# A change to a kernel

A Trainium2 kernel in Tile. Each change is traced through the code before it is run; then its result is given, and at the end why.

## The inputs

From the reference program:

~~~python
D_MODEL = 2048
BATCH = 1
SEQ = 256
DEPTH = 2
HEAD_DIM = 128
ROPE_THETA = 10000.0
Q_BLK = 128
NSA_HEADS = 8
NSA_KV_HEADS = 2
NSA_GROUP = NSA_HEADS // NSA_KV_HEADS
CMP_LEN = 32
CMP_STRIDE = 16
SEL_LEN = 64
SEL_TOPK = 16
WIN = 512
SEL_FORCE = 1.0e4
SB_HEADS = 8
DIFF_HEADS = 8
LAMBDA_STD = 0.1
N_EVEN = (DEPTH + 1) // 2
N_ODD = DEPTH // 2
DEEPNORM_ALPHA = (2.0 * DEPTH) ** 0.25
DEEPNORM_BETA = (8.0 * DEPTH) ** -0.25
LN_EPS = 1e-5
RMS_EPS = 1e-5
A_Q = NSA_HEADS * HEAD_DIM
A_KV = NSA_KV_HEADS * HEAD_DIM
A_GATES = 3 * NSA_HEADS
B_W = SB_HEADS * HEAD_DIM
EVEN_SIZES = (A_Q, A_KV, A_KV, A_KV, A_KV, A_KV, A_KV, A_GATES, A_Q, B_W, B_W, B_W, B_W)
EVEN_IN = A_Q + 6 * A_KV + A_GATES + A_Q + 4 * B_W
EVEN_OUT = A_Q + B_W
C_W = DIFF_HEADS * 2 * HEAD_DIM
ODD_SIZES = (C_W, C_W, C_W, C_W)
ODD_IN = 4 * C_W
ODD_OUT = C_W
kernel_name = 'hybrid_nsa_stickbreak_diffattn_deepnorm'
_drawn_inputs = setup_inputs
def setup_inputs(seed: int = 0) -> dict:
    key = jax.random.key(seed)
    k = jax.random.split(key, 24)
    nrm = lambda kk, shape, sc: jax.random.normal(kk, shape, jnp.float32) * sc
    d = HEAD_DIM
    return {
        'x': nrm(k[0], (BATCH, SEQ, D_MODEL), 1.0),
        'ev_w_in': nrm(k[1], (N_EVEN, D_MODEL, EVEN_IN), D_MODEL ** -0.5),
        'ev_pe_k': nrm(k[2], (N_EVEN, CMP_LEN, d), 0.1),
        'ev_pe_v': nrm(k[3], (N_EVEN, CMP_LEN, d), 0.1),
        'ev_w1_k': nrm(k[4], (N_EVEN, CMP_LEN * d, d), (CMP_LEN * d) ** -0.5),
        'ev_w2_k': nrm(k[5], (N_EVEN, d, d), d ** -0.5),
        'ev_w1_v': nrm(k[6], (N_EVEN, CMP_LEN * d, d), (CMP_LEN * d) ** -0.5),
        'ev_w2_v': nrm(k[7], (N_EVEN, d, d), d ** -0.5),
        'ev_w_out': nrm(k[8], (N_EVEN, EVEN_OUT, D_MODEL), EVEN_OUT ** -0.5 * DEEPNORM_BETA),
        'ev_ln_g': 1.0 + nrm(k[9], (N_EVEN, D_MODEL), 0.02),
        'ev_ln_b': nrm(k[10], (N_EVEN, D_MODEL), 0.02),
        'od_w_in': nrm(k[11], (N_ODD, D_MODEL, ODD_IN), D_MODEL ** -0.5),
        'od_lq1': nrm(k[12], (N_ODD, d), LAMBDA_STD),
        'od_lk1': nrm(k[13], (N_ODD, d), LAMBDA_STD),
        'od_lq2': nrm(k[14], (N_ODD, d), LAMBDA_STD),
        'od_lk2': nrm(k[15], (N_ODD, d), LAMBDA_STD),
        'od_gn_g': 1.0 + nrm(k[16], (N_ODD, DIFF_HEADS * 2 * d), 0.02),
        'od_w_out': nrm(k[17], (N_ODD, ODD_OUT, D_MODEL), ODD_OUT ** -0.5 * DEEPNORM_BETA),
        'od_ln_g': 1.0 + nrm(k[18], (N_ODD, D_MODEL), 0.02),
        'od_ln_b': nrm(k[19], (N_ODD, D_MODEL), 0.02),
    }
def setup_inputs(seed=0):
    import zlib
    import numpy as np
    out = dict(_drawn_inputs(seed))
    spreads = {}
    factors = {'ev_pe_k': 8.0,
     'ev_pe_v': 8.0,
     'ev_w1_k': 7.295,
     'ev_w2_k': 7.713,
     'ev_ln_g': 2.714,
     'od_lq1': 3.571,
     'od_lk1': 3.935,
     'od_lq2': 5.347,
     'od_lk2': 5.36,
     'od_gn_g': 8.0,
     'od_ln_g': 2.843,
     'od_ln_b': 2.913}
    for name, (base, spread) in spreads.items():
        noise = np.random.default_rng([zlib.crc32(name.encode()), seed]).standard_normal(out[name].shape)
        drawn = base * np.exp(spread * noise) if base else spread * noise
        out[name] = __import__('jax').numpy.asarray(drawn.astype(out[name].dtype))
    for name, factor in factors.items():
        out[name] = (out[name] * factor).astype(out[name].dtype)
    return out
~~~

## The kernel

This version passes the check below.

~~~python
import math
from contextlib import ExitStack
import numpy as np
import concourse.bass as bass
import concourse.tile as tile
from concourse import mybir
from concourse._compat import with_exitstack
F32 = mybir.dt.float32
F32R = mybir.dt.float32r
AF = mybir.ActivationFunctionType
ALU = mybir.AluOpType
P = 128
SEQ = 256
DM = 2048
NK = DM // P
HD = 128
NT = SEQ // P
SCALE = HD ** -0.5
BIG = 1.0e30
ALPHA = 4.0 ** 0.25
LN_EPS = 1e-5
RMS_EPS = 1e-5
LAMBDA_INIT = 0.8 - 0.6 * math.exp(-0.3)
NCMP = 15
N_WARM = 9
_SIZES = (1024, 256, 256, 256, 256, 256, 256, 24, 1024, 1024, 1024, 1024, 1024)
_NAMES = ("qa", "kc", "vc", "ks", "vs", "kw", "vw", "ga", "gate_a", "qb", "kb", "vb", "gate_b")
_OFF = dict(zip(_NAMES, np.cumsum((0,) + _SIZES[:-1]).tolist()))
EV_WS = (["kc", "vc", "ks", "kw"], "qa", "qb", "kb", "gate_a", "gate_b")
EV_XS_W = 390
_CW = (("cosq", 256), ("sinq", 256), ("cosk", 256), ("sink", 256), ("mpos", 256), ("mneg", 256),
       ("mcmp", 30), ("rowv", 2), ("ident", 128))
_CO = {}
_o = 0
for _n, _w in _CW:
    _CO[_n] = (_o, _w)
    _o += _w
NCST = _o
def _constants():
    pos = np.arange(SEQ, dtype=np.float32)
    inv = np.float32(10000.0) ** (-np.arange(0, HD, 2, dtype=np.float32) / np.float32(HD))
    ang = (pos[:, None] * inv[None, :]).astype(np.float32)
    cos = np.cos(ang).T.astype(np.float32)
    sin = np.sin(ang).T.astype(np.float32)
    c = np.zeros((P, NCST), np.float32)
    def put(name, a):
        o, w = _CO[name]
        c[:, o:o + w] = a
    cc = np.concatenate([cos, cos], 0)
    ss = np.concatenate([sin, -sin], 0)
    put("cosq", cc * np.float32(-SCALE))
    put("sinq", ss * np.float32(-SCALE))
    put("cosk", cc)
    put("sink", ss)
    q = np.arange(P)[:, None]
    k = np.arange(P)[None, :]
    z = np.zeros((P, P), np.float32)
    put("mpos", np.concatenate([z, np.where(k > q, BIG, 0.0)], 1))
    put("mneg", np.concatenate([z, np.where(k >= q, -BIG, 0.0)], 1))
    t = np.arange(SEQ).reshape(NT, P).T[:, :, None]
    n = np.arange(NCMP)[None, None, :]
    put("mcmp", np.where(16 * n + 31 > t, BIG, 0.0).reshape(P, 30))
    put("rowv", np.where(t[:, :, 0] >= 31, 1.0, 0.0))
    put("ident", np.eye(P))
    return c
@with_exitstack
def hybrid_trunk(ctx: ExitStack, tc: tile.TileContext, a):
    nc = tc.nc
    PS = bass.MemoryType.PSUM
    cpool = ctx.enter_context(tc.tile_pool(name="cpool", bufs=1))
    wpool = ctx.enter_context(tc.tile_pool(name="wpool", bufs=1))
    upool = ctx.enter_context(tc.tile_pool(name="upool", bufs=1))
    work = ctx.enter_context(tc.tile_pool(name="work", bufs=1))
    small = ctx.enter_context(tc.tile_pool(name="small", bufs=4))
    pp = ctx.enter_context(tc.tile_pool(name="pp", bufs=1, space=PS))
    NU = 28
    nc.scalar.preload_act_table_set("natural_log_exp_and_others")
    NW = 12
    def unit(name, shape, dt=F32):
        return upool.tile([P] + list(shape), dt, tag="unit", bufs=NU, name=name)
    def wk(name, shape, parts=P, dt=F32):
        return work.tile([parts] + list(shape), dt, tag="w", bufs=NW, name=name)
    def acc(name):
        return pp.tile([P, 512], F32, tag="acc", bufs=3, name=name)
    def ps_s(name):
        return pp.tile([P, 512], F32, tag="s", bufs=2, name=name)
    def ps_t(name):
        return pp.tile([P, 512], F32, tag="t", bufs=2, name=name)
    def ps_o(name):
        return pp.tile([P, 512], F32, tag="o", bufs=1, name=name)
    zero = cpool.tile([P, 512], mybir.dt.bfloat16, name="zero")
    nc.vector.memset(zero, 0.0)
    idle = ps_o("idle")
    for _ in range(N_WARM):
        nc.tensor.matmul(idle, zero[:, :P], zero, start=True, stop=True)
    def split(h, l, src):
        nc.scalar.copy(h, src)
        nc.vector.tensor_sub(l, src, h.bitcast(F32))
    def mm3(o, lhs, rhs, start, stop):
        (ah, al), (bh, bl) = lhs, rhs
        nc.tensor.matmul(o, ah, bh, start=start, stop=False, skip_group_check=True)
        nc.tensor.matmul(o, ah, bl, start=False, stop=False, skip_group_check=True)
        nc.tensor.matmul(o, al, bh, start=False, stop=stop, skip_group_check=True)
    def raw_tile(n):
        return wpool.tile([P, 2048], F32, tag="wr", bufs=3, name="wr")[:, :n]
    def part(name, n):
        return wpool.tile([P, 1024], F32R, tag=name, bufs=4, name=name)[:, :n]
    def unit_part(name, n):
        return unit(name, [1024], F32R)[:, :n]
    def load_split(src, n, alloc=part, pieces=None, m=1):
        raw = raw_tile(n)
        if not pieces:
            nc.sync.dma_start(raw, src)
        out = []
        for s in range(2):
            h, l = alloc("wh", n // 2), alloc("wl", n // 2)
            w = n // 2 // m
            for j in range(m):
                d = slice((m * s + j) * w, (m * s + j + 1) * w)
                if pieces:
                    pieces(m * s + j)
                    nc.sync.dma_start(raw[:, d], src[:, d])
                split(h[:, j * w:(j + 1) * w], l[:, j * w:(j + 1) * w], raw[:, d])
            out.append((h, l))
        return out
    staged = []
    def tick():
        for g in staged[:2]:
            if next(g, g) is g:
                staged.remove(g)
    def drain():
        while staged:
            tick()
    def ws_block(src, ps, xh, xl):
        parts = load_split(src.rearrange("p k c -> p (k c)"), 2048)
        for k in range(NK):
            h, l = (t.rearrange("p (k c) -> p k c", c=P)[:, k % 8, :] for t in parts[k // 8])
            nc.tensor.matmul(ps, h, xh(k), start=(k == 0), stop=False)
            nc.tensor.matmul(ps, h, xl(k), start=False, stop=False)
            nc.tensor.matmul(ps, l, xh(k), start=False, stop=(k == NK - 1))
    def ws_pair(src, i, name, xh, xl):
        ps = acc(name)
        for c in range(2):
            ws_block(src[i + c], ps[:, c * SEQ:(c + 1) * SEQ], xh, xl)
            tick()
        return ps.rearrange("p (c t) -> p c t", c=2)
    def xs_parts(src, w, kc, alloc=part, pieces=None, m=1):
        return load_split(src[:, 4 * kc:4 * kc + 4, :].rearrange("p k c -> p (k c)"), 4 * w, alloc, pieces, m)
    def xs_mm(o, t, parts, half, k0, w, xh, xl, start, stop, c0=0):
        h, l = (p.rearrange("p (k c) -> p k c", c=w) for p in parts[half])
        s = slice(t * P, (t + 1) * P)
        cs = slice(c0, c0 + o.shape[1])
        for j in range(2):
            k = k0 + 2 * half + j
            nc.tensor.matmul(o, xh(k)[:, s], h[:, j, cs], start=(start and j == 0), stop=False)
            nc.tensor.matmul(o, xh(k)[:, s], l[:, j, cs], start=False, stop=False)
            nc.tensor.matmul(o, xl(k)[:, s], h[:, j, cs], start=False, stop=(stop and j == 1))
    def xs_group(src, w, name, xh, xl, ahead=None):
        ps = [acc(f"{name}{t}") for t in range(NT)]
        for kc in range(4):
            m = 2 if ahead and kc < 1 else 1
            parts = xs_parts(src, w, kc, part, ahead and (lambda j: ahead(kc, j * 2 // m, 2 // m)), m)
            for half in range(2):
                for t in range(NT):
                    xs_mm(ps[t][:, :w], t, parts, half, 4 * kc, w, xh, xl, kc + half == 0, kc + half == 4)
            tick()
        return ps
    def xs_apart(src, name, xh, xl, in_units, orders, ready, n_last=1):
        parts = [None] * 4
        for t in range(NT):
            n = n_last if t == NT - 1 else 1
            for c in range(n):
                w = 512 // n
                ps = acc(f"{name}{t}{c}")
                for i, kc in enumerate(orders[t]):
                    if parts[kc] is None:
                        parts[kc] = xs_parts(src, 512, kc, unit_part if kc in in_units else part)
                    for half in range(2):
                        xs_mm(ps[:, :w], t, parts[kc], half, 4 * kc, 512, xh, xl, i + half == 0, i + half == 4, c * w)
                    tick()
                ready(t, c * w, ps[:, :w])
    cst = cpool.tile([P, NCST], F32, name="cst")
    sml = cpool.tile([P, 112], F32, name="sml")
    def C(name):
        o, w = _CO[name]
        return cst[:, o:o + w]
    def new_lhs(name):
        return ([unit(f"{name}h{i}", [4, SEQ], F32R) for i in range(4)],
                [unit(f"{name}l{i}", [4, SEQ], F32R) for i in range(4)])
    def lhs_of(parts):
        return [lambda k, t=t: t[k // 4][:, k % 4, :] for t in parts]
    xT = new_lhs("xT")
    xh, xl = lhs_of(xT)
    xraw = [unit("xraw", [4, SEQ]) for _ in range(4)]
    def load_x(i, k, n):
        xr = xraw[i][:, k:k + n]
        nc.sync.dma_start(xr, a["xT"][:, 4 * i + k:4 * i + k + n, :])
        split(xT[0][i][:, k:k + n], xT[1][i][:, k:k + n], xr)
    first = xs_group(a["ev_xs"][0], EV_XS_W, "ev0_", xh, xl, load_x)
    ident = C("ident")
    rst1 = cpool.tile([P, 2, 256], F32, name="rst1")
    rst0 = cpool.tile([P, 2, 128], F32, name="rst0")
    for r in (rst1, rst0):
        nc.gpsimd.memset(r, 1.0)
        nc.gpsimd.memset(r[:, :, r.shape[2] - 1:], 0.0)
    rst = (rst0, rst1)
    nlam = cpool.tile([P, 1], F32, name="nlam")
    gn1 = cpool.tile([P, NK], F32, name="gn1")
    def load_constants():
        nc.sync.dma_start(cst, a["cst"])
        nc.sync.dma_start(sml, a["sml"])
        lqk = wk("lqk", [4, HD])
        nc.sync.dma_start(lqk, bass.AP(tensor=a["lqk"].tensor, offset=a["lqk"].offset, ap=[[0, P], [HD, 4], [1, HD]]))
        lsum = cpool.tile([P, 4], F32, name="lsum")
        ljunk = wk("ljunk", [HD])
        for i in range(2):
            nc.vector.scalar_tensor_tensor(ljunk, lqk[:, 2 * i], 1.0, lqk[:, 2 * i + 1], op0=ALU.mult, op1=ALU.mult,
                                           accum_out=lsum[:, i:i + 1])
        nc.scalar.activation(lsum[:, 2:4], lsum[:, 0:2], AF.Exp)
        nc.vector.scalar_tensor_tensor(nlam, lsum[:, 3:4], LAMBDA_INIT, lsum[:, 2:3], op0=ALU.subtract, op1=ALU.subtract)
        nc.vector.tensor_scalar(gn1, sml[:, 64:80], 1.0 - LAMBDA_INIT, None, op0=ALU.mult)
    def rope(ps, cos, sin, out):
        t1 = wk("rope1", [2, SEQ])
        t2 = wk("rope2", [2, SEQ])
        bc = lambda x: x[:, None, :].to_broadcast([x.shape[0], 2, SEQ])
        nc.vector.tensor_mul(t1, ps, bc(cos))
        nc.vector.tensor_mul(t2[0:64], ps[64:128], bc(sin[64:128]))
        nc.vector.tensor_mul(t2[64:128], ps[0:64], bc(sin[0:64]))
        nc.vector.tensor_add(out, t1, t2)
    def log_sigmoid_parts(g, w, tag):
        e = wk(tag, [512])[:, :w]
        nc.scalar.activation(e, g, AF.Abs)
        nc.scalar.activation(e, e, AF.Exp, scale=-1.0)
        nc.scalar.activation(e, e, AF.Ln, bias=1.0)
        return e
    def sigmoid_from(g, w):
        e = log_sigmoid_parts(g, w, "sg_e")
        nc.vector.scalar_tensor_tensor(e, g, 0.0, e, op0=ALU.min, op1=ALU.subtract)
        nc.scalar.activation(e, e, AF.Exp)
        return e
    def silu(g, w):
        e = sigmoid_from(g, w)
        s = wk("silu", [512])[:, :w]
        nc.vector.tensor_mul(s, e, g)
        return s
    def rsqrt(out, v, n, name):
        y = small.tile([P, n], F32, name=name + "y")
        u = small.tile([P, n], F32, name=name + "u")
        nc.scalar.activation(y, v, AF.Ln)
        nc.scalar.activation(y, y, AF.Exp, scale=-0.5)
        nc.vector.tensor_mul(u, y, y)
        nc.vector.tensor_mul(u, u, v)
        nc.vector.tensor_scalar(u, u, -0.5, 1.5, op0=ALU.mult, op1=ALU.add)
        nc.vector.tensor_mul(out, u, y)
    def softmax_rows(ps, n, mask, name):
        sm = wk(name, [2, 256])
        st = small.tile([P, 6], F32, name=name + "st")
        for c in range(2):
            nc.vector.tensor_tensor_reduce(out=sm[:, c, :n], in0=ps[:, c, :], in1=mask[:, 256 - n:], op0=ALU.add,
                                           op1=ALU.min, scale=1.0, scalar=3.0e38, accum_out=st[:, c:c + 1])
        for c in range(2):
            nc.scalar.activation(sm[:, c, :n], sm[:, c, :n], AF.Exp, scale=-1.0, bias=st[:, c:c + 1],
                                 accum_out=st[:, 2 + c:3 + c])
        nc.vector.reciprocal(st[:, 4:6], st[:, 2:4])
        return sm, st[:, 4:6]
    def transposed(p, t, ps):
        for k in range(t + 1):
            o = (t + k) * P
            nc.tensor.transpose(ps[:, o:o + P], p[:, k * P:(k + 1) * P], ident)
    def add_pv(o, v, pT, start, stop):
        nc.tensor.matmul(o, v(0), pT[:, 0:256], start=start, stop=False, skip_group_check=True)
        nc.tensor.matmul(o[:, P:], v(1), pT[:, 256:384], start=False, stop=stop, skip_group_check=True)
    ws, xs = a["ev_ws"], a["ev_xs"]
    vsw = [unit(f"vsw{i}", [NT, 512], F32R) for i in range(2)]
    vb = [unit(f"vb{i}", [NT, 512]) for i in range(2)]
    gat = cpool.tile([P, NT, 24], F32, name="gat")
    for g in range(4):
        if g == 2:
            load_constants()
        ps = first if g == 0 else xs_group(xs[g], EV_XS_W, f"ev{g}_", xh, xl)
        for t in range(NT):
            if g == 0:
                s = sigmoid_from(ps[t][:, :24], 24)
                nc.vector.tensor_copy(gat[:, t], s)
            c0 = 24 if g == 0 else 0
            while c0 < EV_XS_W:
                d = EV_XS_W * g + c0 - 24
                n = min(EV_XS_W - c0, 512 - d % 512)
                dst = slice(d % 512, d % 512 + n)
                if d < 512:
                    split(vsw[0][:, t, dst], vsw[1][:, t, dst], ps[t][:, c0:c0 + n])
                else:
                    nc.scalar.copy(vb[d // 512 - 1][:, t, dst], ps[t][:, c0:c0 + n])
                c0 += n
    gv = gat.rearrange("p t (h b) -> p t h b", b=3)
    gcmp = cpool.tile([P, NT, 8], F32, name="gcmp")
    nc.vector.tensor_mul(gcmp, gv[:, :, :, 0], C("rowv")[:, :, None].to_broadcast([P, NT, 8]))
    kvT = unit("kvT", [2, 2, SEQ])
    for i in range(2):
        ps = ws_pair(ws, 2 * i, f"kc{i}", xh, xl)
        nc.scalar.copy(kvT[:, i], ps)
    kr = [unit(f"kr{i}", [2, 2, SEQ], F32R) for i in range(2)]
    for i in range(2):
        ps = ws_pair(ws, 4 + 2 * i, f"kr{i}", xh, xl)
        k = wk("kr", [2, SEQ])
        rope(ps, C("cosk"), C("sink"), k)
        split(kr[0][:, :, i, :], kr[1][:, :, i, :], k)
    kcmpT = cpool.tile([P, 2, NCMP], F32, name="kcmpT")
    vcmp = [cpool.tile([NCMP, 2, HD], F32R, name=f"vcmp{i}") for i in range(2)]
    def compress(i):
        blk = unit("blk", [32, 30])
        base = kvT[:, i, 0, 0:1]
        src = bass.AP(tensor=base.tensor, offset=base.offset,
                      ap=[list(base.ap[0]), [1, 32], [SEQ, 2], [16, NCMP]])
        pe = sml[:, 32 * i:32 * i + 32]
        nc.vector.tensor_add(blk.rearrange("p l (h n) -> p l h n", h=2), src,
                             pe[:, :, None, None].to_broadcast([P, 32, 2, NCMP]))
        yield
        ps = ps_s("cmp1")
        for c in range(2):
            w1 = [unit("w1", [8, HD]) for _ in range(2)]
            for j in range(2):
                nc.sync.dma_start(w1[j], a["w1"][i, :, 16 * c + 8 * j:16 * c + 8 * j + 8, :])
            for l2 in range(16):
                l = 16 * c + l2
                j = l % 4
                nc.tensor.matmul(ps[32 * j:32 * j + 30, :HD], blk[:, l, :], w1[l2 // 8][:, l2 % 8, :],
                                 start=(l < 4), stop=(l >= 28), skip_group_check=True)
        hs = wk("cmph", [HD])
        h4 = wk("cmph4", [4, HD], 30)
        for j in range(4):
            nc.vector.tensor_copy(h4[:, j], ps[32 * j:32 * j + 30, :HD])
        nc.vector.tensor_add(h4[:, 0:2], h4[:, 0:2], h4[:, 2:4])
        nc.vector.tensor_add(h4[:, 0], h4[:, 0], h4[:, 1])
        e = h4[:, 2]
        nc.scalar.activation(e, h4[:, 0], AF.Abs)
        nc.scalar.activation(e, e, AF.Exp, scale=-1.0)
        nc.scalar.activation(e, e, AF.Ln, bias=1.0)
        nc.vector.scalar_tensor_tensor(e, h4[:, 0], 0.0, e, op0=ALU.min, op1=ALU.subtract)
        nc.scalar.activation(e, e, AF.Exp)
        nc.vector.tensor_mul(hs[:30], h4[:, 0], e)
        yield
        pt = ps_t("cmpt")
        nc.tensor.transpose(pt[:, :30], hs[:30], ident[:30, :30])
        hT = wk("cmphT", [30])
        nc.vector.tensor_copy(hT, pt[:, :30])
        w2 = wk("w2", [HD])
        nc.sync.dma_start(w2, a["w2"][i])
        yield
        ps2 = ps_s("cmp2")
        if i == 0:
            nc.tensor.matmul(ps2[:, :30], w2, hT, start=True, stop=True)
            nc.vector.tensor_copy(kcmpT.rearrange("p h n -> p (h n)"), ps2[:, :30])
        else:
            for h in range(2):
                nc.tensor.matmul(ps2[:NCMP, h * HD:(h + 1) * HD], hT[:, h * NCMP:(h + 1) * NCMP], w2,
                                 start=True, stop=True)
            split(*[z.rearrange("p h n -> p (h n)") for z in vcmp], ps2[:NCMP, :256])
    oT = new_lhs("oT")
    hold = []
    def nsa_proj(i):
        ps = ws_pair(ws, 8 + 2 * i, f"qa{i}", xh, xl)
        qc = wk("qc", [2, SEQ])
        nc.scalar.activation(qc, ps, AF.Copy, scale=-SCALE)
        qr = wk("qr", [2, SEQ])
        rope(ps, C("cosq"), C("sinq"), qr)
        qs = unit("qs", [2, 2, SEQ], F32R)
        split(qs[:, 0], qs[:, 1], qr)
        return qc, qs
    def nsa_attn(i, qc, qs):
        kv = i // 2
        sc = ps_s("sc")
        scv = sc[:, :60].rearrange("p (h t n) -> p h t n", h=2, t=NT)
        for h in range(2):
            for t in range(NT):
                nc.tensor.matmul(scv[:, h, t, :], qc[:, h, t * P:(t + 1) * P], kcmpT[:, kv, :], start=True, stop=True)
        pc = small.tile([P, 4, NCMP], F32, name="pc", bufs=2)
        stc = small.tile([P, 12], F32, name="stc")
        m2 = C("mcmp")[:, None, :].to_broadcast([P, 2, 30])
        nc.vector.tensor_add(pc.rearrange("p (h t) n -> p h (t n)", h=2), sc[:, :60].rearrange("p (h x) -> p h x", h=2), m2)
        bc4 = lambda x: x[:, :, None].to_broadcast([P, 4, NCMP])
        nc.vector.tensor_reduce(stc[:, 0:4], pc, op=ALU.min, axis=mybir.AxisListType.X)
        nc.vector.tensor_sub(pc, pc, bc4(stc[:, 0:4]))
        nc.scalar.activation(pc, pc, AF.Exp, scale=-1.0)
        nc.vector.tensor_reduce(stc[:, 4:8], pc, op=ALU.add, axis=mybir.AxisListType.X)
        nc.vector.reciprocal(stc[:, 8:12], stc[:, 4:8])
        nc.vector.tensor_mul(stc[:, 8:12].rearrange("p (h t) -> p h t", h=2),
                             stc[:, 8:12].rearrange("p (h t) -> p h t", h=2),
                             gcmp[:, :, 2 * i:2 * i + 2].rearrange("p t h -> p h t"))
        nc.vector.tensor_mul(pc, pc, bc4(stc[:, 8:12]))
        def scores(h):
            hh = 2 * i + h
            out = []
            for t in range(NT):
                n = (t + 1) * P
                s = ps_s("ss")[:, :2 * n].rearrange("p (b n) -> p b n", b=2)
                mm3(s, [qs[:, j, h, t * P:(t + 1) * P] for j in range(2)], [z[:, kv, :, :n] for z in kr], True, True)
                p, r = softmax_rows(s, n, C("mpos"), "sm")
                nc.vector.tensor_mul(r, r, gv[:, t, hh, 1:3])
                for b in range(2):
                    nc.vector.tensor_scalar(p[:, b, :n], p[:, b, :n], r[:, b:b + 1], None, op0=ALU.mult)
                out.append(p)
            return out
        def turned(h, p):
            p0, p1 = ps_t("pT0").rearrange("p (b q) -> p b q", b=2), ps_t("pT1")[:, :256].rearrange("p (b q) -> p b q", b=2)
            for b in range(2):
                nc.tensor.transpose(p0[:, b, :P], p[0][:, b, :P], ident)
                nc.tensor.transpose(p0[:, b, P:], p[1][:, b, :P], ident)
                nc.tensor.transpose(p1[:, b], p[1][:, b, P:], ident)
            split(pk0[0][:, :, h], pk0[1][:, :, h], p0)
            split(pk1[0][:, :, h], pk1[1][:, :, h], p1)
        p0 = scores(0)
        yield
        tc_ = ps_t("tcmp")
        for x in range(4):
            nc.tensor.transpose(tc_[:NCMP, x * P:(x + 1) * P], pc[:, x, :], ident)
        pcT = [wk(f"pcT{j}", [2 * SEQ], NCMP, F32R) for j in range(2)]
        split(*pcT, tc_[:NCMP, :])
        pk0 = [unit(f"pk0{j}", [2, 2, SEQ], F32R) for j in range(2)]
        pk1 = [wk(f"pk1{j}", [2, 2, P], P, F32R) for j in range(2)]
        turned(0, p0)
        p1 = scores(1)
        yield
        turned(1, p1)
        yield
        po = ps_o("po")
        late = po.rearrange("p (h t) -> p h t", h=2)[:, :, P:]
        v = lambda k, b: [z[:, k, b * 256 + kv * HD:b * 256 + (kv + 1) * HD] for z in vsw]
        for b in range(2):
            mm3(po, v(0, b), [z[:, b].rearrange("p h q -> p (h q)") for z in pk0], b == 0, False)
            mm3(late, v(1, b), [z[:, b] for z in pk1], False, False)
        mm3(po, [z[:, kv] for z in vcmp], pcT, False, True)
        po = po.rearrange("p (h t) -> p h t", h=2)
        if i % 2 == 0:
            hold.append(unit("hold", [4, SEQ]))
        nc.scalar.copy(hold[-1][:, 2 * (i % 2):2 * (i % 2) + 2], po)
    def sb_proj(i):
        ps = ws_pair(ws, 16 + 2 * i, f"qb{i}", xh, xl)
        qb = wk("qc", [2, SEQ])
        nc.scalar.activation(qb, ps, AF.Copy, scale=SCALE)
        ps = ws_pair(ws, 24 + 2 * i, f"kb{i}", xh, xl)
        kb = wk("qr", [2, SEQ])
        nc.scalar.copy(kb, ps)
        return qb, kb
    def sb_attn(i, qb, kb):
        a = []
        for t in range(NT):
            n = (t + 1) * P
            zp = ps_s("sz")[:, :2 * n]
            for h in range(2):
                nc.tensor.matmul(zp[:, h * n:(h + 1) * n], qb[:, h, t * P:(t + 1) * P], kb[:, h, :n],
                                 start=True, stop=True)
            z = wk("sbz", [512])[:, :2 * n]
            z3 = z.rearrange("p (h n) -> p h n", h=2)
            nc.vector.tensor_add(z3, zp.rearrange("p (h n) -> p h n", h=2),
                                 C("mneg")[:, None, 256 - n:].to_broadcast([P, 2, n]))
            e = log_sigmoid_parts(z, 2 * n, "sbe")
            nc.vector.scalar_tensor_tensor(e, z, 0.0, e, op0=ALU.max, op1=ALU.add)
            cum = wk("sbc", [512])[:, :2 * n]
            nc.vector.tensor_tensor_scan(cum[:, ::-1], rst[t].rearrange("p h n -> p (h n)")[:, ::-1], e[:, ::-1], 0.0,
                                         op0=ALU.mult, op1=ALU.add)
            nc.vector.tensor_sub(z, z, cum)
            nc.scalar.activation(z, z, AF.Exp)
            a.append(z3)
        yield
        yield
        aT = []
        for h in range(2):
            pT = ps_t(f"pTb{h}")
            for t in range(NT):
                transposed(a[t][:, h], t, pT)
            pTs = wk(f"pTs{h}", [384])
            nc.scalar.copy(pTs, pT[:, :384])
            aT.append(pTs)
        yield
        po = ps_o("po").rearrange("p (h t) -> p h t", h=2)
        for h in range(2):
            hh = 2 * i + h
            v = lambda k: vb[hh // 4][:, k, hh % 4 * HD:(hh % 4 + 1) * HD]
            add_pv(po[:, h, :], v, aT[h], True, True)
        if i % 2 == 0:
            hold.append(unit("hold", [4, SEQ]))
        nc.scalar.copy(hold[-1][:, 2 * (i % 2):2 * (i % 2) + 2], po)
    def gate_pair(i):
        ps = ws_pair(ws, 32 + 2 * i, f"gate{i}", xh, xl)
        s = silu(ps.rearrange("p c t -> p (c t)"), 512)
        sl = slice(2 * (i % 2), 2 * (i % 2) + 2)
        nc.vector.tensor_mul(s, s, hold[i // 2][:, sl].rearrange("p c t -> p (c t)"))
        split(oT[0][i // 2][:, sl].rearrange("p c t -> p (c t)"), oT[1][i // 2][:, sl].rearrange("p c t -> p (c t)"), s)
    steps = [(nsa_proj, nsa_attn, i) for i in range(4)] + [(sb_proj, sb_attn, i) for i in range(4)]
    for n, (proj, attn, i) in enumerate(steps):
        now = proj(i)
        if n < 2:
            staged.append(compress(n))
        if n == 0:
            first = now
        elif n == 1:
            staged.append(attn(0, *first))
            staged.append(attn(1, *now))
        else:
            staged.append(attn(i, *now))
    for i in range(8):
        gate_pair(i)
    def cols(halves, c):
        return halves[c // 2][:, c % 2 * 512:(c % 2 + 1) * 512]
    def load_gb(g_src, b_src):
        gb = []
        for src in (g_src, b_src):
            us = [unit("lngb", [1024]) for _ in range(2)]
            for j in range(2):
                nc.sync.dma_start(us[j], src[j * 1024:(j + 1) * 1024].partition_broadcast(P))
            gb.append(us)
        return gb
    def out_layer(wout, lhs, resid, name, finish, g=None, n_last=1):
        oh, ol = lhs_of(lhs)
        stats = [small.tile([P, 8, 6], F32, name=f"bn{t}", bufs=2) for t in range(NT)]
        count = [0] * NT
        def ready(c, t, c0, ps):
            n = ps.shape[1]
            r = cols(resid[t], c)[:, c0:c0 + n]
            nc.vector.scalar_tensor_tensor(r, r, ALPHA, ps, op0=ALU.mult, op1=ALU.add)
            nc.vector.bn_stats(stats[t][:, count[t]], r)
            count[t] += 1
            end = c == 3 and c0 + n == 512
            if end:
                mv = small.tile([P, 8], F32, name="mv")
                nc.vector.bn_aggr(mv[:, 0:2], stats[t][:, :count[t]])
                mean, var, y, ve, u, rstd, nmr = (mv[:, j:j + 1] for j in range(7))
                nc.scalar.activation(y, var, AF.Ln, bias=eps)
                nc.vector.tensor_scalar(ve, var, LN_EPS, None, op0=ALU.add)
                nc.scalar.activation(y, y, AF.Exp, scale=-0.5)
                nc.vector.scalar_tensor_tensor(u, y, ve, y, op0=ALU.mult, op1=ALU.mult)
                nc.vector.scalar_tensor_tensor(nmr, mean, -1.0, y, op0=ALU.mult, op1=ALU.mult)
                nc.vector.tensor_scalar(u, u, -0.5, 1.5, op0=ALU.mult, op1=ALU.add)
                nc.vector.tensor_mul(nmr, nmr, u)
                nc.vector.tensor_mul(rstd, u, y)
            if g is not None:
                nc.vector.tensor_mul(r, r, cols(g, c)[:, c0:c0 + n])
            if end:
                f = finish(t, rstd, nmr)
                next(f)
                staged.append(f)
        for c in range(3):
            ps = xs_group(wout[c], 512, f"{name}{c}_", oh, ol)
            for t in range(NT):
                ready(c, t, 0, ps[t])
        xs_apart(wout[3], f"{name}3_", oh, ol, (0, 1), ((0, 1, 2, 3), (2, 3, 0, 1)),
                 lambda t, c0, ps: ready(3, t, c0, ps), n_last)
    eps = cpool.tile([P, 1], F32, name="eps")
    nc.vector.memset(eps, LN_EPS)
    resid = []
    for t in range(NT):
        x = [unit(f"x{t}", [1024]) for _ in range(2)]
        for j in range(2):
            nc.sync.dma_start(x[j], a["x"][t * P:(t + 1) * P, j * 1024:(j + 1) * 1024])
        resid.append(x)
    yT = new_lhs("yT")
    def normalise(t, scale, bias):
        for c in range(4):
            r = cols(resid[t], c)
            nc.scalar.activation(r, r, AF.Identity, scale=scale, bias=bias)
        yield
        ts = slice(t * P, (t + 1) * P)
        for c in range(4):
            pt = ps_t("yt")
            y = wk("yt", [4, P])
            for k in range(4):
                nc.tensor.transpose(pt[:, k * P:(k + 1) * P], cols(resid[t], c)[:, k * P:(k + 1) * P], ident)
            for k in range(4):
                j = 4 * c + k
                nc.vector.tensor_scalar(y[:, k], pt[:, k * P:(k + 1) * P], sml[:, 80 + j:81 + j], sml[:, 96 + j:97 + j],
                                        op0=ALU.mult, op1=ALU.add)
            split(yT[0][c][:, :, ts], yT[1][c][:, :, ts], y)
            yield
    out_layer(a["ev_wo"], oT, resid, "eo", normalise)
    yh, yl = lhs_of(yT)
    ws, xs = a["od_ws"], a["od_xs"]
    v1 = [[unit(f"v1_{g}", [NT, 512], F32R) for _ in range(2)] for g in range(4)]
    xs_apart(xs[0], "odv0_", yh, yl, (2, 3), ((0, 1, 2, 3),) * 2, lambda t, c0, ps: split(*[z[:, t] for z in v1[0]], ps))
    def scale_resid(g, b):
        for c in range(4):
            for t in range(NT):
                r = cols(resid[t], c)
                nc.vector.tensor_mul(r, r, cols(g, c))
                nc.vector.tensor_add(r, r, cols(b, c))
                yield
    staged.append(scale_resid(*load_gb(a["ev_g"], a["ev_b"])))
    for g in range(1, 4):
        ps = xs_group(xs[g], 512, f"odv{g}_", yh, yl)
        for t in range(NT):
            split(*[z[:, t] for z in v1[g]], ps[t])
    o1 = []
    rms = cpool.tile([P, 8, NT], F32, name="rms")
    def diff_proj(h):
        ps = ws_pair(ws, 4 * h, f"q{h}", yh, yl)
        q = wk("qr", [2, SEQ])
        rope(ps, C("cosq"), C("sinq"), q)
        ps = ws_pair(ws, 4 * h + 2, f"k{h}", yh, yl)
        k = wk("qc", [2, SEQ])
        rope(ps, C("cosk"), C("sink"), k)
        ks = unit("ks", [2, 2, SEQ], F32R)
        split(ks[:, 0], ks[:, 1], k)
        q1 = wk("q1", [2, 2, P], P, F32R)
        split(q1[:, 0], q1[:, 1], q[:, :, P:])
        return q, k, q1, ks
    def diff_attn(h, q, k, q1, ks):
        yield
        ps_ = []
        for t in range(NT):
            n = (t + 1) * P
            s = ps_s("sd")[:, :2 * n].rearrange("p (b n) -> p b n", b=2)
            for c in range(2):
                if t == 0:
                    nc.tensor.matmul(s[:, c], q[:, c, :P], k[:, c, :P], start=True, stop=True)
                else:
                    mm3(s[:, c], [q1[:, j, c] for j in range(2)], [ks[:, j, c] for j in range(2)], True, True)
            p, r = softmax_rows(s, n, C("mpos"), "sm")
            nc.vector.tensor_mul(r[:, 1:2], r[:, 1:2], nlam)
            nc.scalar.activation(p[:, 1, :n], p[:, 1, :n], AF.Copy, scale=r[:, 1:2])
            nc.vector.scalar_tensor_tensor(p[:, 0, :n], p[:, 0, :n], r[:, 0:1], p[:, 1, :n], op0=ALU.mult, op1=ALU.add)
            ps_.append(p[:, 0])
        yield
        yield
        aT = ps_t("aT")
        for t in range(NT):
            transposed(ps_[t], t, aT)
        aTs = [wk(f"aTs{j}", [384], P, F32R) for j in range(2)]
        split(*aTs, aT[:, :384])
        yield
        po = ps_o("po").rearrange("p (t e) -> p t e", t=NT)
        vv = lambda kt: [z[:, kt, (h % 2) * 256:(h % 2) * 256 + 256] for z in v1[h // 2]]
        aa = lambda j: [z[:, j * P:(j + 1) * P] for z in aTs]
        mm3(po[:, 0], aa(0), vv(0), True, True)
        mm3(po[:, 1], aa(1), vv(0), True, False)
        mm3(po[:, 1], aa(2), vv(1), False, True)
        if h % 2 == 0:
            o1.append(unit("o1", [NT, 512]))
        o = o1[-1][:, :, (h % 2) * 256:(h % 2) * 256 + 256]
        nc.vector.tensor_copy(o, po)
        ss = small.tile([P, NT], F32, name="ss")
        for t in range(NT):
            sq = wk("sq", [256])
            nc.scalar.activation(sq, po[:, t], AF.Square, accum_out=ss[:, t:t + 1])
        nc.vector.tensor_scalar(ss, ss, 1.0 / 256.0, RMS_EPS, op0=ALU.mult, op1=ALU.add)
        rsqrt(rms[:, h], ss, NT, "rms")
    for h in range(8):
        staged.append(diff_attn(h, *diff_proj(h)))
    oT = new_lhs("oT1")
    def gate_group(g):
        ps = xs_group(xs[4 + g], 512, f"odg{g}_", yh, yl)
        sg = []
        for t in range(NT):
            s = silu(ps[t], 512)
            for j in range(2):
                sl = slice(j * 256, j * 256 + 256)
                nc.vector.scalar_tensor_tensor(s[:, sl], o1[g][:, t, sl], rms[:, 2 * g + j, t:t + 1], s[:, sl],
                                               op0=ALU.mult, op1=ALU.mult)
            sg.append(s)
        return sg
    def gate_out(g, sg):
        yield
        for j in range(2):
            pt = ps_t("ot").rearrange("p (b t) -> p b t", b=2)
            for b in range(2):
                for t in range(NT):
                    c = 2 * j + b
                    nc.tensor.transpose(pt[:, b, t * P:(t + 1) * P], sg[t][:, c * P:(c + 1) * P], ident)
            for b in range(2):
                c = 2 * j + b
                gs = gn1[:, 4 * g + c:4 * g + c + 1]
                nc.scalar.activation(oT[0][g][:, c], pt[:, b], AF.Copy, scale=gs)
                nc.vector.scalar_tensor_tensor(oT[1][g][:, c], pt[:, b], gs, oT[0][g][:, c].bitcast(F32),
                                               op0=ALU.mult, op1=ALU.subtract)
    for g in range(4):
        staged.append(gate_out(g, gate_group(g)))
    drain()
    g, b = load_gb(a["od_g"], a["od_b"])
    def store(t, scale, bias):
        last = t == NT - 1
        us = [None] * 4
        if last:
            us = [None, ps_s("u1"), ps_s("u2"), ps_t("u3")]
            diag = wk("diag", [P])
            for c in range(1, 4):
                nc.tensor.matmul(us[c], ident, cols(b, c), start=True, stop=False)
            nc.vector.tensor_scalar(diag, ident, bias, None, op0=ALU.mult)
            for c in range(1, 4):
                nc.tensor.matmul(us[c], diag, cols(g, c), start=False, stop=True)
        yield
        for c in range(4):
            r = cols(resid[t], c)
            u = us[c]
            if u is None:
                u = wk("u", [512])
                nc.vector.scalar_tensor_tensor(u, cols(g, c), bias, cols(b, c), op0=ALU.mult, op1=ALU.add)
            n = 256 if last and c == 3 else 512
            for j in range(0, 512, n):
                nc.vector.scalar_tensor_tensor(r[:, j:j + n], r[:, j:j + n], scale, u[:, j:j + n],
                                               op0=ALU.mult, op1=ALU.add)
                nc.sync.dma_start(a["out"][t * P:(t + 1) * P, c * 512 + j:c * 512 + j + n], r[:, j:j + n])
            yield
    out_layer(a["od_wo"], oT, resid, "oo", store, g, 2)
    drain()
def _layout(x, ev_w_in, ev_pe_k, ev_pe_v, ev_w1_k, ev_w2_k, ev_w1_v, ev_w2_v, ev_w_out, ev_ln_g, ev_ln_b,
            od_w_in, od_lq1, od_lk1, od_lq2, od_lk2, od_gn_g, od_w_out, od_ln_g, od_ln_b):
    f = lambda z: np.ascontiguousarray(np.asarray(z))
    def grouped(w, width):
        n = w.shape[1] // width
        return f(w.reshape(NK, P, n, width).transpose(2, 1, 0, 3))
    x = np.asarray(x)[0]
    w = np.asarray(ev_w_in)[0]
    col = lambda n: w[:, _OFF[n]:_OFF[n] + _SIZES[_NAMES.index(n)]]
    ws_cols = [col(n) for n in ("kc", "vc", "ks", "kw", "qa", "qb", "kb", "gate_a", "gate_b")]
    xs_cols = [col(n) for n in ("ga", "vs", "vw", "vb")]
    wo = np.asarray(od_w_in)[0]
    q, k, v, g = (wo[:, i * DM:(i + 1) * DM] for i in range(4))
    qk = np.concatenate([q.reshape(DM, 8, 256), k.reshape(DM, 8, 256)], axis=2).reshape(DM, 2 * DM)
    return {
        "x": f(x),
        "xT": f(x.T.reshape(NK, P, SEQ).transpose(1, 0, 2)),
        "cst": _constants(),
        "sml": f(np.concatenate([np.asarray(ev_pe_k)[0].T, np.asarray(ev_pe_v)[0].T,
                                 np.asarray(od_gn_g)[0].reshape(NK, P).T,
                                 np.asarray(ev_ln_g)[0].reshape(NK, P).T,
                                 np.asarray(ev_ln_b)[0].reshape(NK, P).T], axis=1)),
        "lqk": f(np.concatenate([np.asarray(z) for z in (od_lq1, od_lk1, od_lq2, od_lk2)], axis=0)),
        "ev_ws": grouped(np.concatenate(ws_cols, axis=1), P),
        "ev_xs": grouped(np.concatenate(xs_cols, axis=1), EV_XS_W),
        "w1": f(np.stack([np.asarray(z)[0].reshape(32, P, HD).transpose(1, 0, 2) for z in (ev_w1_k, ev_w1_v)])),
        "w2": f(np.stack([np.asarray(z)[0] for z in (ev_w2_k, ev_w2_v)])),
        "ev_wo": grouped(np.asarray(ev_w_out)[0], 512),
        "ev_g": f(np.asarray(ev_ln_g)[0]),
        "ev_b": f(np.asarray(ev_ln_b)[0]),
        "od_ws": grouped(qk, P),
        "od_xs": grouped(np.concatenate([v, g], axis=1), 512),
        "od_wo": grouped(np.asarray(od_w_out)[0], 512),
        "od_g": f(np.asarray(od_ln_g)[0]),
        "od_b": f(np.asarray(od_ln_b)[0]),
    }
def build(arrays):
    import concourse.bacc as bacc
    nc = bacc.Bacc("TRN2", target_bir_lowering=False, num_devices=1)
    aps = {n: nc.dram_tensor(f"in_{n}_dram", v.shape, mybir.dt.from_np(v.dtype), kind="ExternalInput").ap()
           for n, v in arrays.items()}
    aps["out"] = nc.dram_tensor("out_0_dram", (SEQ, DM), F32, kind="ExternalOutput").ap()
    with tile.TileContext(nc) as tc:
        hybrid_trunk(tc, aps)
    return nc
def kernel(**inputs):
    from concourse.bass_utils import run_bass_kernel_spmd as run
    arrays = _layout(**inputs)
    nc = build(arrays)
    r = run(nc, [{f"in_{n}_dram": v for n, v in arrays.items()}], core_ids=[0])
    return r.results[0]["out_0_dram"].reshape(1, SEQ, DM)
~~~

## The check

Each version is built for the chip and then run in the instruction-level simulator with its race detector on. The run must end, and the outputs must be finite and agree with the reference within bounds. A version can fail by a data race, a semaphore race, a deadlock, NaN or inf, wrong values, a read of memory that it has not written, or a refusal by the build. The simulator fills memory that was never written with NaN and refuses most reads of bytes that still belong to an earlier tile. Tile gives a tile its slot at its first write; tiles of one tag take their slots in the order in which the code first writes them, while other ready work may be reordered; a deadlock over slots is found when the kernel is built. The race detector takes semaphore waits and drains, with what follows from them, as order. Queue order serves between TensorE's matmuls and transposes, except in the row-tile case below; on another engine it does not order a compute instruction's write after an earlier compute instruction's read, whatever the distance. It also counts as data races, when nothing orders them, two engines on one PSUM bank and 32-partition quadrant, reads included; two matmuls from different row tiles of one tiling mode into one bank and quadrant; and two Pool instructions in which different Q7 cores both read or both write the same 16 partitions, the cores being counted from each operand's start partition. A wait on an engine's compute instruction covers its earlier compute instructions. Most reads of SBUF or PSUM bytes last written under another tensor's name are refused, padding included.

## Change 1, to the kernel above

~~~diff
--- before.py
+++ after.py
@@ -23,6 +23,7 @@
 LAMBDA_INIT = 0.8 - 0.6 * math.exp(-0.3)
 NCMP = 15
 N_WARM = 9
+LIMIT = 3
 _SIZES = (1024, 256, 256, 256, 256, 256, 256, 24, 1024, 1024, 1024, 1024, 1024)
 _NAMES = ("qa", "kc", "vc", "ks", "vs", "kw", "vw", "ga", "gate_a", "qb", "kb", "vb", "gate_b")
 _OFF = dict(zip(_NAMES, np.cumsum((0,) + _SIZES[:-1]).tolist()))
@@ -125,7 +126,7 @@
         return out
     staged = []
     def tick():
-        for g in staged[:2]:
+        for g in staged[:LIMIT]:
             if next(g, g) is g:
                 staged.remove(g)
     def drain():
@@ -160,9 +161,11 @@
         for kc in range(4):
             m = 2 if ahead and kc < 1 else 1
             parts = xs_parts(src, w, kc, part, ahead and (lambda j: ahead(kc, j * 2 // m, 2 // m)), m)
-            for half in range(2):
-                for t in range(NT):
-                    xs_mm(ps[t][:, :w], t, parts, half, 4 * kc, w, xh, xl, kc + half == 0, kc + half == 4)
+            order = [(half, t) for half in range(2) for t in range(NT)]
+            if not ahead:
+                order.sort(key=lambda z: z[1])
+            for half, t in order:
+                xs_mm(ps[t][:, :w], t, parts, half, 4 * kc, w, xh, xl, kc + half == 0, kc + half == 4)
             tick()
         return ps
     def xs_apart(src, name, xh, xl, in_units, orders, ready, n_last=1):
@@ -307,6 +310,7 @@
         split(kr[0][:, :, i, :], kr[1][:, :, i, :], k)
     kcmpT = cpool.tile([P, 2, NCMP], F32, name="kcmpT")
     vcmp = [cpool.tile([NCMP, 2, HD], F32R, name=f"vcmp{i}") for i in range(2)]
+    made = set()
     def compress(i):
         blk = unit("blk", [32, 30])
         base = kvT[:, i, 0, 0:1]
@@ -315,6 +319,7 @@
         pe = sml[:, 32 * i:32 * i + 32]
         nc.vector.tensor_add(blk.rearrange("p l (h n) -> p l h n", h=2), src,
                              pe[:, :, None, None].to_broadcast([P, 32, 2, NCMP]))
+        yield
         yield
         ps = ps_s("cmp1")
         for c in range(2):
@@ -340,6 +345,7 @@
         nc.scalar.activation(e, e, AF.Exp)
         nc.vector.tensor_mul(hs[:30], h4[:, 0], e)
         yield
+        yield
         pt = ps_t("cmpt")
         nc.tensor.transpose(pt[:, :30], hs[:30], ident[:30, :30])
         hT = wk("cmphT", [30])
@@ -356,6 +362,7 @@
                 nc.tensor.matmul(ps2[:NCMP, h * HD:(h + 1) * HD], hT[:, h * NCMP:(h + 1) * NCMP], w2,
                                  start=True, stop=True)
             split(*[z.rearrange("p h n -> p (h n)") for z in vcmp], ps2[:NCMP, :256])
+        made.add(i)
     oT = new_lhs("oT")
     hold = []
     def nsa_proj(i):
@@ -368,6 +375,8 @@
         split(qs[:, 0], qs[:, 1], qr)
         return qc, qs
     def nsa_attn(i, qc, qs):
+        while 0 not in made:
+            yield
         kv = i // 2
         sc = ps_s("sc")
         scv = sc[:, :60].rearrange("p (h t n) -> p h t n", h=2, t=NT)
@@ -411,6 +420,7 @@
             split(pk1[0][:, :, h], pk1[1][:, :, h], p1)
         p0 = scores(0)
         yield
+        yield
         tc_ = ps_t("tcmp")
         for x in range(4):
             nc.tensor.transpose(tc_[:NCMP, x * P:(x + 1) * P], pc[:, x, :], ident)
@@ -421,8 +431,11 @@
         turned(0, p0)
         p1 = scores(1)
         yield
+        yield
         turned(1, p1)
         yield
+        while 1 not in made:
+            yield
         po = ps_o("po")
         late = po.rearrange("p (h t) -> p h t", h=2)[:, :, P:]
         v = lambda k, b: [z[:, k, b * 256 + kv * HD:b * 256 + (kv + 1) * HD] for z in vsw]
@@ -693,7 +706,7 @@
             if u is None:
                 u = wk("u", [512])
                 nc.vector.scalar_tensor_tensor(u, cols(g, c), bias, cols(b, c), op0=ALU.mult, op1=ALU.add)
-            n = 256 if last and c == 3 else 512
+            n = 256 if last and c in (0, 3) else 512
             for j in range(0, 512, n):
                 nc.vector.scalar_tensor_tensor(r[:, j:j + n], r[:, j:j + n], scale, u[:, j:j + n],
                                                op0=ALU.mult, op1=ALU.add)
~~~

### Trace

1. Hunks in order.
 - `LIMIT = 3`: a Python constant.
 - `tick()` advances up to three generators instead of two. This touches the interleaving of every staged generator, hence tags "w" (12), "unit" (28), "pc" (2), "s", "t", "o".
 - `xs_group`: the matmul order inside a chunk becomes t-major unless `ahead` is given. Two `acc` tiles, same operands.
 - `made = set()`, two extra `yield`s in `compress`, and `made.add(i)` at its end.
 - `nsa_attn`: waits on `made`, plus an extra `yield` after `scores(0)` and another after `scores(1)`.
 - `store`: the last row block's c == 0 is also cut into two 256-column pieces.

2. `xs_group`. `sort(key=z[1])` is stable, giving (0,t0),(1,t0),(0,t1),(1,t1). For each `ps[t]` the first matmul still has kc + half == 0, j == 0 and the last has kc + half == 4, j == 1. kc + half == 4 holds only for kc=3, half=1, since kc stops at 3. Each t has its own 2 KiB tile, so one group's start flag does not clear the other's bits. This closes.

3. `store`. `n = 256` for c in (0, 3): j = 0, 256. For c == 0, `us[0]` is None, so `u = wk("u", [512])` is filled whole before the loop and `u[:, j:j+n]` is in range. The two stores cover columns 0..255 and 256..511 exactly. This closes.

4. `compress` and `made`. Number the ticks from the first with something staged. `ws_pair` ticks twice, so `nsa_proj` gives 2 and `sb_proj` gives 4.
 - `nsa_proj(0)`: nothing staged; c0 is appended afterwards.
 - `nsa_proj(1)`, T1-T2: c0 makes nexts 1 and 2. Then c1, a0, a1 are appended.
 - `nsa_proj(2)`, T3-T4: c0 nexts 3, 4; c1 nexts 1, 2; a0 spins in `while 0 not in made`. a2 is appended.
 - `nsa_proj(3)`, T5-T6: c0 next 5, then it finishes at T6 and adds 0. In the same tick c1 reaches next 4, and a0, later in the copied slice, passes its loop. a3 is appended.
 - `sb_proj(0)`, T7-T10: c1 next 5 at T7, ends at T8 and adds 1.
 Does a0 read `kcmpT` or `vcmp` before it is written? `kcmpT` is written at T6 ahead of a0's `sc`; `vcmp` is written at T8, ahead of any `po`. The guards do their job.

5. Length of each attention generator once its guard is open. `nsa_attn`: next 1 does `scores(0)`, 2 is the added yield, 3 does `tcmp`, `turned(0)`, `scores(1)`, 4 is the added yield, 5 does `turned(1)`, 6 does `po` and writes `hold`. Six nexts. `sb_attn`: 1 scores, 2 empty, 3 transposes, 4 `po` and `hold`. Four nexts, unchanged. Before the change `nsa_attn` also took four, so no generator could pass an earlier one.

6. Suspicion: `hold` is a list filled by order of completion: `if i % 2 == 0: hold.append(...)`, then a write to `hold[-1][:, 2 * (i % 2):...]`. Can an sb generator finish before an earlier nsa one? Continuing the ticks with the first three of the list:
 - a0: nexts 1..6 at T6..T11. a1: T7..T12.
 - T9: the list is [a0,a1,a2,a3], so a2 starts; its nexts run T9..T14. s0 is appended after T10.
 - `sb_proj(1)`, T11-T14. T11: a0, a1, a2; a0 ends. T12: a1, a2, a3; a1 ends and a3 makes next 1. T13: the list is [a2,a3,s0], so a3 next 2 and s0 next 1. T14: a2 ends, a3 next 3, s0 next 2. s1 is appended.
 - `sb_proj(2)`: T15: a3 next 4, s0 next 3, s1 next 1. T16: a3 next 5, **s0 next 4, finished**, s1 next 2. T17: a3 next 6, finished; s1 next 3. T18: s1 finished.
 So s0 overtakes a3 by one tick.

7. Consequence for `hold`. a0 appends hold[0] and a1 fills its columns 2:4. a2 at T14 appends hold[1] and fills 0:2. s0 at T16 appends hold[2] and fills 0:2. a3 at T17 has i = 3, appends nothing, and writes `hold[-1][:, 2:4]`, which is now hold[2]. s1 at T18 writes the same columns of hold[2] over it. No other line writes hold[1][:, 2:4].
 `gate_pair(3)` then reads `hold[i // 2][:, sl]` with i // 2 = 1 and sl = 2:4: 512 values per partition that nobody wrote under that tile's name. The "unit" tag has 28 slots and recycles them among `xraw`, `kvT`, `blk`, `w1`, `qs`, `pk0` and others, so the slot either holds an earlier tile's bytes, whose read is refused, or was never written. Python raises nothing, because hold[1] exists.

8. Could the build stop earlier on slots? "pc" (2): a2's pc is first written at T9, after a0's `tcmp` transposes at T8, so it is free. "w" (12): after T8 and `qb`, live are qc2, qc3, qb (3), a0's pcT, pk1, p1 (6) and a1's p0 (2), eleven. At T9 a1's `pcT` pair asks for slots 12 and 13. pcT[1] needs a release: both transposes of a1's p0[0] go into pT0, which can take the second "t" slot while `tcmp` holds the first, so p0[0] is released by ready work. pk1[1] likewise can take the slot of a0's p1[0], once a0's T10 transposes take the "t" slot that a1's pT0 gives back. For `scores(1)`, a0's p1[1] frees one slot, and the sc matmuls of a2 can free qc2 through the "s" slot released by the first softmax. After that a0's `po` matmuls read out four tiles. A way through exists, but it depends on ready TensorE work being taken out of code order; a slot deadlock remains possible, not certain.

9. "unit" (28) near T9: xT 8, vsw 2, vb 2, kr 2, qs 3, pk0 4, a total of 21, with `hold` still to come. This closes. Later phases: `diff_proj` gives four ticks per five-next generator, so at most two are staged in steady state and all are of one kind; `o1[-1]` keeps its order.

10. Weighing. The misplaced `hold` write follows from plain Python order, on every schedule. If the build succeeds, `gate_pair(3)` reads the unwritten half of hold[1], before any output comparison could show the wrong heads. The crowded "w" tag is the only candidate to stop it sooner, and step 8 finds a release for each request. The forecast is a refused read of bytes that this tile never wrote.

Verdict before the run: it reads memory that it has not written, or goes out of bounds (chance of passing: 3 in 100).

### Result

The version read memory that it had not written, or went out of bounds.

~~~text
RuntimeError: Attempt to read data for sbuf tensor hold_2820 (id: 358) accessed memory that's potentially conflicting with
  - w1_1782 (line 81, id: 238)
~~~

## Trying a fix

Steps 6 and 7 found this: hold_2820 (id 358) is hold[1], whose columns 2:4 a3 never fills, and w1_1782 (id 238) likely names the slot's earlier "unit" tile. Each write needs its own pair's key. `o1[-1]` keeps its order, with generators of one length.

~~~diff
--- before.py
+++ after.py
@@ -365,5 +365,5 @@
         made.add(i)
     oT = new_lhs("oT")
-    hold = []
+    hold = {}
     def nsa_proj(i):
         ps = ws_pair(ws, 8 + 2 * i, f"qa{i}", xh, xl)
@@ -445,7 +445,7 @@
         mm3(po, [z[:, kv] for z in vcmp], pcT, False, True)
         po = po.rearrange("p (h t) -> p h t", h=2)
-        if i % 2 == 0:
-            hold.append(unit("hold", [4, SEQ]))
-        nc.scalar.copy(hold[-1][:, 2 * (i % 2):2 * (i % 2) + 2], po)
+        if i // 2 not in hold:
+            hold[i // 2] = unit("hold", [4, SEQ])
+        nc.scalar.copy(hold[i // 2][:, 2 * (i % 2):2 * (i % 2) + 2], po)
     def sb_proj(i):
         ps = ws_pair(ws, 16 + 2 * i, f"qb{i}", xh, xl)
@@ -492,7 +492,7 @@
             v = lambda k: vb[hh // 4][:, k, hh % 4 * HD:(hh % 4 + 1) * HD]
             add_pv(po[:, h, :], v, aT[h], True, True)
-        if i % 2 == 0:
-            hold.append(unit("hold", [4, SEQ]))
-        nc.scalar.copy(hold[-1][:, 2 * (i % 2):2 * (i % 2) + 2], po)
+        if i // 2 + 2 not in hold:
+            hold[i // 2 + 2] = unit("hold", [4, SEQ])
+        nc.scalar.copy(hold[i // 2 + 2][:, 2 * (i % 2):2 * (i % 2) + 2], po)
     def gate_pair(i):
         ps = ws_pair(ws, 32 + 2 * i, f"gate{i}", xh, xl)
~~~

Keys 0 and 1 belong to the nsa pairs, 2 and 3 to the sb pairs, which is what `gate_pair` reads. At T17 a3 writes hold[1], whoever finished at T16. The count of "unit" tiles and their order of first writes stay the same, and the failing version already got through slot allocation. What remains is a fault in the second layer or the split store, hidden so far by the early stop; none is visible in the code. Chance of passing: 92 in 100.

The patched version passed the check.

The run confirms that pair keys cure the read and that the rest of the change, three generators per tick included, passes the simulator's check; the patched version was not run on a chip. The patch adds no order and gives up nothing: `sb_attn` 0 may still finish first. `LIMIT = 2` would be another place to mend, with `nsa_attn` 3 ending at T20 and `sb_attn` 0 at T22, but it takes back part of the change. It was not run.

## Why change 1 failed

The code decides it: a position taken from completion order, `hold[-1]`, names the right tile only while generators finish in the order in which they were staged, whereas `gate_pair` reads by pair number. In the first kernel every staged `nsa_attn` and `sb_attn` took four nexts, two at a time, so none overtook another.

A chip would be harmed, by the code itself (not run): two NSA heads would be gated from stale bytes, likely those of `w1`, and their real output lost.

The trace in hindsight. Step 6 decided it, with step 7, and the recount agrees with its tick table. The result settles the doubt in step 8: the build completed, so the possible slot deadlock on "w" did not occur; the patched version, with the same tiles first written in the same order, completed it too. Step 8's release path was argued rather than proved, and was marked so. The pass also bears out steps 2 and 3 as far as the simulator's check goes; the first run stopped before it could compare any output.

To carry over. When a change alters the number of yields or how many staged generators advance per tick, tabulate the finishing ticks and check every shared list that is appended to or indexed with `[-1]` at completion.
